# A change to a kernel

A Trainium2 kernel in raw Bass for eight cores. Each change is traced through the code before it is run; then its result is given, and at the end why.

## The inputs

From the reference program:

~~~python
D_MODEL = 1024
BATCH = 8
SEQ = 4096
DEPTH = 1
HEAD_DIM = 64
MIX_WIDTH = D_MODEL
ATTN_WIDTH = MIX_WIDTH // 2
SGU_WIDTH = MIX_WIDTH - ATTN_WIDTH
N_Q_HEADS = ATTN_WIDTH // HEAD_DIM
N_KV_HEADS = 2
Q_PER_KV = N_Q_HEADS // N_KV_HEADS
KV_WIDTH = N_KV_HEADS * HEAD_DIM
N_SGU_HEADS = 8
SGU_HEAD_DIM = SGU_WIDTH // N_SGU_HEADS
WINDOW = 128
BLOCK = 128
CHUNK = 128
NORM_EPS = 1e-5
NEG_INF = -1e30
SPLIT_SIZES = (ATTN_WIDTH, KV_WIDTH, KV_WIDTH, ATTN_WIDTH, SGU_WIDTH, SGU_WIDTH, SGU_WIDTH)
IN_WIDTH = sum(SPLIT_SIZES)
kernel_name = "hybrid_swa_sink_gmlp_parallel_heads"
def setup_inputs(seed: int = 0) -> dict:
    key = jax.random.key(seed)
    ks = jax.random.split(key, 12)
    f32 = jnp.float32
    x = jax.random.normal(ks[0], (BATCH, SEQ, D_MODEL), f32)
    norm_g = 1.0 + 0.02 * jax.random.normal(ks[1], (DEPTH, D_MODEL), f32)
    w_in = jax.random.normal(ks[2], (DEPTH, D_MODEL, IN_WIDTH), f32) * D_MODEL ** -0.5
    b_in = 0.02 * jax.random.normal(ks[3], (DEPTH, IN_WIDTH), f32)
    attn_sinks = 0.5 * jax.random.normal(ks[4], (DEPTH, N_Q_HEADS), f32)
    sgu_ln_g = 1.0 + 0.02 * jax.random.normal(ks[5], (DEPTH, SGU_WIDTH), f32)
    sgu_ln_b = 0.02 * jax.random.normal(ks[6], (DEPTH, SGU_WIDTH), f32)
    sgu_w = jax.random.normal(ks[7], (DEPTH, N_SGU_HEADS, CHUNK, CHUNK), f32) * CHUNK ** -0.5
    sgu_b = 1.0 + 0.02 * jax.random.normal(ks[8], (DEPTH, N_SGU_HEADS, CHUNK), f32)
    w_out = jax.random.normal(ks[9], (DEPTH, MIX_WIDTH, D_MODEL), f32) * MIX_WIDTH ** -0.5
    b_out = 0.02 * jax.random.normal(ks[10], (DEPTH, D_MODEL), f32)
    final_norm_g = 1.0 + 0.02 * jax.random.normal(ks[11], (D_MODEL,), f32)
    return {"x": x, "norm_g": norm_g, "w_in": w_in, "b_in": b_in,
            "attn_sinks": attn_sinks, "sgu_ln_g": sgu_ln_g, "sgu_ln_b": sgu_ln_b,
            "sgu_w": sgu_w, "sgu_b": sgu_b, "w_out": w_out, "b_out": b_out,
            "final_norm_g": final_norm_g}
~~~

## The kernel

This version passes the check below. Parts that the changes do not touch are left out, as marked.

~~~python
from contextlib import ExitStack
import itertools
import numpy as np
import ml_dtypes
import concourse.bass as bass
import concourse.mybir as mybir
from concourse.bass_utils import run_bass_kernel_spmd
F32 = mybir.dt.float32
BF16 = mybir.dt.bfloat16
AF = mybir.ActivationFunctionType
ALU = mybir.AluOpType
D = 1024
T = 4096
NCORES = 8
NT = T // 128
NS = T // 512
EPS = 1e-5
NCB = 22
CB_U, CB_VS, CB_ZS, CB_ZA, CB_Q, CB_K, CB_V = 0, 4, 8, 12, 16, 20, 21
# ... lines 20 to 26 left out
LAST_PARTS = (512, 384, 128)
def build_program():
# ... lines 29 to 45 left out
    def out_rows(n):
        return out_d[n * 128:(n + 1) * 128, :]
    with ExitStack() as es:
        def sb(name, shape, dt):
            return es.enter_context(nc.sbuf_tensor(name, list(shape), dt))
        def sem(name):
            return es.enter_context(nc.semaphore(name))
        w_all = sb("w_all", [128, NCB, 8, 128], BF16)
        w_out = sb("w_out_bf", [128, 8, D], BF16)
        xa = sb("xa", [128, 4, D], F32)
        xe = sb("xe", [128, 4, D], F32)
        xn = sb("xn", [128, 3, D], BF16)
# ... lines 58 to 66 left out
        PT = sb("PT", [128, 2, 1536], BF16)
        ET = sb("ET", [128, 2, 1536], BF16)
        LR = sb("LR", [128, 2, 512], F32)
# ... lines 70 to 76 stand in the diff
        WT = sb("WT_bf", [128, 8, 128], BF16)
        Cmat = sb("Cmat", [128, 4, 128], F32)
        pa = sb("pack_a_sb", [128, PA_W], F32)
        pb = sb("pack_b_sb", [128, PB_W], F32)
        bout = sb("bout_sb", [128, D], F32)
        gf = sb("gf_sb", [128, D], F32)
        nh = sb("neghalf", [128, 4], F32)
        eps_t = sb("eps_t", [128, 1], F32)
        dmy = sb("dmy", [128, 32], F32)
        st_ss = sb("st_ss", [128, 2, 4], F32)
        st_ms = sb("st_ms", [128, 2, 4], F32)
# ... lines 88 to 92 left out
        st_fs = sb("st_fs", [128, 4], F32)
        st_fm = sb("st_fm", [128, 4], F32)
        st_fr = sb("st_fr", [128, 4], F32)
# ... lines 96 to 98 left out
        ident = pa[:, PA_ID:PA_W].bitcast(BF16)
        sinks = pb[:, PB_SINK:PB_SINK + 4]
        lnb, lng = pb[:, PB_LNB:PB_LNB + 4], pb[:, PB_LNG:PB_LNG + 4]
# ... lines 102 to 107 stand in the diff
        s_sc, s_pv, s_et, s_ln, s_er = sem("s_sc"), sem("s_pv"), sem("s_et"), sem("s_ln"), sem("s_er")
        s_mk, s_fd, s_za, s_ma, s_ms = sem("s_mk"), sem("s_fd"), sem("s_za"), sem("s_ma"), sem("s_ms")
        s_uz, s_gv, s_bn, s_mv, s_ve, s_lr, s_vl = (sem(n) for n in ("s_uz", "s_gv", "s_bn", "s_mv", "s_ve", "s_lr", "s_vl"))
# ... lines 111 to 117 stand in the diff
        d_xt = [sem(f"d_xt{i}") for i in range(4)]
        d_wo = [sem(f"d_wo{i}") for i in range(8)]
        d_pa, d_pb, d_bvs, d_wT, d_bsB, d_bout, d_gf = (sem(n) for n in ("d_pa", "d_pb", "d_bvs", "d_wT", "d_bsB", "d_bout", "d_gf"))
        d_o = [sem(f"d_o{i}") for i in range(4)]
        d_end, d_end0 = [sem(f"d_end{i}") for i in range(1, 5)], sem("d_end0")
        at, used = {}, [0] * 8
        def bank(b):
            return pp[:, b, :]
        def stage(cb):
            i = cb % 8
            return xe[:, i, :] if i < 4 else mix32[:, (i - 4) * D:(i - 3) * D]
        def landed(cb):
            i = cb % 8
            return (d_xe[i] if i < 4 else d_mx[i - 4]), 16 * (cb // 8 + 1)
        def converted(cb):
            if cb in POOL_W:
                return s_wp, POOL_W.index(cb) + 1
# ... lines 135 to 143 left out
        def tensor(e):
            issued = {"scores": 0, "products": 0}
            def banks_free(banks):
                for b in banks:
                    if used[b]:
                        e.wait_ge(done[b], used[b])
            def take(name, b):
                used[b] += 1
                at[name] = (b, used[b])
                if used[b] > 1:
                    e.wait_ge(done[b], used[b] - 1)
# ... lines 155 to 175 left out
            def need_xT(st, tt):
                if st < 2:
                    b, k = at["T", st, tt]
                    e.wait_ge(done[b], k)
# ... lines 180 to 278 left out
            def mix(st, jj, b):
                take((f"mix{jj}", st), b)
                if jj == 0:
                    e.wait_ge(s_vl, 4 * st + 4)
                for pc in range(4):
                    for hh in range(2):
                        i = e.matmul(bank(b)[hh * 64:(hh + 1) * 64, pc * 128:(pc + 1) * 128], lhsT=vln[:, pc, (2 * jj + hh) * 64:(2 * jj + hh + 1) * 64],
                                     rhs=WT[:, 2 * jj + hh, :], start=(pc == 0), stop=True, skip_group_check=True)
                i.then_inc(full[b], 1)
# ... lines 288 to 306 left out
            def half_out(n, hf, b):
                out(n, hf, b, 512 * hf, 512)
# ... lines 309 to 380 left out
            for st in range(1, NS - 1):
# ... lines 382 to 391 left out
                mix(st, 0, 7)
                if st > 1:
                    fm("q1", x1, CB_Q + 1, 6)
                    fm("q2", x1, CB_Q + 2, 0)
# ... lines 396 to 416 stand in the diff
                mix(st, 3, 7)
                half_out(o + 3, 1, 6)
                fm("u0", x1, CB_U, 0)
                fm("u1", x1, CB_U + 1, 1)
                vs(x1, 0, 7)
                fm("u2", x1, CB_U + 2, 2)
                vs(x1, 1, 3)
                fm("u3", x1, CB_U + 3, 6)
# ... lines 425 to 434 left out
            st, o = NS - 1, 4 * (NS - 2)
            n = 4 * st
            half_out(o, 0, 6)
            scores(n + 1)
            products(n)
# ... lines 440 to 461 stand in the diff
            out(n + 3, 0, 0, 0, 512)
            out(n + 3, 1, 7, 512, 384)
            out(n + 3, 2, 6, 896, 128)
        def scalar(e):
            warmed = itertools.count(1)
# ... lines 467 to 470 left out
            def into_junk(which):
                if squared["last"]:
                    e.wait_ge(s_sqx if squared["last"] == "x" else s_sqo, squared[squared["last"]])
                squared[which] += 1
                squared["last"] = which
            def square_x(st, tt):
                e.wait_ge(d_xa[tt], 16 * (st + 1))
                into_junk("x")
                e.activation(out=junk[:], in_=xa[:, tt, :], func=AF.Square, accum_out=st_ss[:, st % 2, tt:tt + 1]).then_inc(s_sqx, 1)
            def scale_x(tt):
                e.wait_ge(s_rsx, rsx_of(0, tt))
                if tt == 3:
                    b, k = at["T", 0, 0]
                    e.wait_ge(full[b], k)
                e.activation(out=xn[:, tt % 3, :], in_=xa[:, tt, :], func=AF.Copy, scale=st_rs[:, 0, tt:tt + 1]).then_inc(s_xna, 1)
            def copy_T(st, tt):
                b, k = at["T", st, tt]
                e.wait_ge(full[b], k)
                e.activation(out=wide(st, tt), in_=bank(b).bitcast(BF16).rearrange("p (c t) -> p c t", c=8), func=AF.Copy).then_inc(done[b], 1)
            def fm(name, st, cb, dst, func):
                b, k = at[name, st]
                e.wait_ge(full[b], k)
                e.activation(out=dst, in_=bank(b), func=func, bias=bias_fm[:, cb:cb + 1]).then_inc(done[b], 1)
# ... lines 494 to 498 left out
            def gelu_u(st, c):
                if st:
                    e.wait_ge(s_ms, 4 * (st - 1) + c + 1)
                fm(f"u{c}", st, CB_U + c, uT[:, c, :], AF.Gelu)
            def gelu_vs(st, tt):
                b, k = at[f"vs{tt}", st]
                e.wait_ge(done[b], k)
                vb = tt
                e.activation(out=vs_f[:, vb, :], in_=vs_f[:, vb, :], func=AF.Gelu).then_inc(s_gv, 1)
            def silu_zs(st, c):
                if st:
                    e.wait_ge(s_uz, 4 * (st - 1) + c + 1)
                fm(f"zs{c}", st, CB_ZS + c, zsT[:, c, :], AF.Silu)
            def silu_za(st, c):
                if st and c == 0:
                    e.wait_ge(s_za, 4 * st)
                fm(f"za{c}", st, CB_ZA + c, zaT[:, c, :], AF.Silu)
            def exp_s(n):
# ... lines 517 to 519 left out
                e.activation(out=ET[:, n % 2, :].rearrange("p (g b) -> p g b", g=2),
                             in_=pp[:, S_BANK:S_BANK + 4, :].rearrange("p (g a) b -> p g (a b)", g=2)[:, :, 0:768], func=AF.Exp,
                             scale=0.125).then_inc(s_et, 1)
            def inverse(n):
                lb = n % 2
                e.wait_ge(s_pv, n + 1)
                if n > 1:
                    e.wait_ge(s_ma, n - 1)
                for c in range(4):
                    i = e.activation(out=LR[:, lb, c * 128:(c + 1) * 128].rearrange("p (h q) -> p h q", h=2),
                                     in_=pp[:, V_BANK:V_BANK + 2, 256 + c * 64:256 + (c + 1) * 64], func=AF.Ln, bias=esink[:, c:c + 1])
                i.then_inc(s_ln, 1)
                e.wait_ge(s_ln, n + 1)
                e.activation(out=LR[:, lb, :], in_=LR[:, lb, :], func=AF.Exp, scale=-1.0).then_inc(s_er, 1)
            def square_o(n, buf):
                for hf in range(2):
                    b, k = at[f"o{hf}", n]
                    e.wait_ge(done[b], k)
                into_junk("o")
                e.activation(out=junk[:], in_=buf[:, n % 4, :], func=AF.Square, accum_out=st_fs[:, n % 4:n % 4 + 1]).then_inc(s_sqo, 1)
# ... lines 540 to 587 left out
            square_x(2, 0)
            square_x(2, 1)
            inverse(2)
            square_x(2, 2)
            square_x(2, 3)
            inverse(3)
# ... lines 594 to 600 left out
            gelu_u(1, 3)
            gelu_vs(1, 3)
            warm(AF.Silu)
# ... lines 604 to 617 stand in the diff
                    q(x1, 1)
                exp_s(n + 1)
                inverse(n)
# ... lines 621 to 648 stand in the diff
                gelu_u(x1, 3)
# ... lines 650 to 691 stand in the diff
            for i, (c0, width) in enumerate(((0, 512), (512, 384))):
                b, k = at[f"o{i}", LAST]
# ... lines 694 to 707 stand in the diff
                e.wait_ge(s, v)
                e.tensor_tensor(out=w_all[:, cb, :, :], in0=stage(cb).rearrange("p (k c) -> p k c", k=8),
                                in1=gcol.unsqueeze(2).to_broadcast([128, 8, 128]), op=ALU.mult).then_inc(s_wd, 1)
            def scale_x(st, tt):
                e.wait_ge(s_rsx, rsx_of(st, tt))
                if st:
                    ot, ow = (st, 0) if tt == 3 else (st - 1, tt or 3)
                    if ot > 1:
                        e.wait_ge(d_xt[ow], 16 * (ot - 1))
                    else:
                        b, k = at["T", ot, ow]
                        e.wait_ge(full[b], k)
                e.tensor_scalar(out=xn[:, tt % 3, :], in0=xa[:, tt, :], scalar1=st_rs[:, st % 2, tt:tt + 1], scalar2=None,
                                op0=ALU.mult).then_inc(s_xnd, 1)
            def copy_T(st, tt):
                b, k = at["T", st, tt]
                e.wait_ge(full[b], k)
                e.tensor_copy(out=wide(st, tt), in_=bank(b).bitcast(BF16).rearrange("p (c t) -> p c t", c=8)).then_inc(done[b], 1)
            def q(st, c):
                b, k = at[f"q{c}", st]
                e.wait_ge(full[b], k)
                e.tensor_scalar(out=qT[:, st % 2, c, :], in0=bank(b), scalar1=bias_fm[:, CB_Q + c:CB_Q + c + 1], scalar2=None,
                                op0=ALU.add).then_inc(done[b], 1)
            def v(st):
# ... lines 732 to 734 left out
                e.tensor_tensor(out=v_r[:, ks:ks + 4, :], in0=bank(b).rearrange("p (a c) -> p a c", a=4),
                                in1=bv_bc.unsqueeze(1).to_broadcast([128, 4, 128]), op=ALU.add).then_inc(done[b], 1)
            def vs_bias(st, tt):
# ... lines 738 to 741 left out
                e.tensor_tensor(out=vs_f[:, tt, :], in0=bank(b), in1=bvs[:], op=ALU.add).then_inc(done[b], 1)
# ... lines 743 to 750 left out
            def vs_norm(st, tt):
# ... lines 752 to 756 left out
                e.tensor_scalar(out=vln[:, tt, :], in0=vs_f[:, t % 4, :], scalar1=st_mv[:, t % 4, 0:1], scalar2=st_lr[:, t % 4:t % 4 + 1],
                                op0=ALU.subtract, op1=ALU.mult).then_inc(s_vl, 1)
            def gate(st, c):
                b, k = at[f"u{c}", st]
                e.wait_ge(done[b], k)
                b, k = at[f"zs{c}", st]
                e.wait_ge(done[b], k)
                e.tensor_tensor(out=uT[:, c, :], in0=uT[:, c, :], in1=zsT[:, c, :], op=ALU.mult).then_inc(s_uz, 1)
            def mixed(st, jj):
                b, k = at[f"mix{jj}", st]
                t = 4 * st + jj
                e.wait_ge(full[b], k)
                if t > 1:
                    e.wait_ge(s_ms, t - 1)
                e.scalar_tensor_tensor(out=sgt[:, jj % 2, :].rearrange("p (c t) -> p c t", c=4), in0=bank(b).rearrange("p (c t) -> p c t", c=4),
                                       scalar=lng[:, jj:jj + 1], in1=Cmat[:, jj, :].unsqueeze(1).to_broadcast([128, 4, 128]),
                                       op0=ALU.mult, op1=ALU.add).then_inc(done[b], 1)
            def mask(n):
                e.wait_ge(s_et, n + 1)
                if n > 1:
                    e.wait_ge(s_pv, n - 1)
                to, of = (t[:, n % 2, :].rearrange("p (i c q) -> p i c q", i=6, c=4) for t in (PT, ET))
                m = mask6.rearrange("p (i q) -> p i q", i=6).unsqueeze(2).to_broadcast([128, 6, 4, 64])
                e.tensor_tensor(out=to, in0=of, in1=m, op=ALU.mult).then_inc(s_mk, 1)
            def fold(n):
                e.wait_ge(s_mk, n + 1)
                for rows, where in ((slice(64, 128), BLK_X), (slice(0, 64), BLK_Y)):
                    to, z = (t[rows, n % 2, :].rearrange("p (i q) -> p i q", i=6) for t in (ET, PT))
                    pick, rest = (slice(w[0], w[1] + 1, w[1] - w[0]) for w in (where, BLK_Z))
                    e.tensor_tensor(out=to[:, pick], in0=z[:, pick], in1=z[:, rest], op=ALU.add).then_inc(s_fd, 1)
            def gated(n):
                st, j, lb = n // 4, n % 4, n % 2
                e.wait_ge(s_za, n + 1)
                if st > 1 and j == 0:
                    b, k = at["o1", 4 * (st - 2) + 3]
                    e.wait_ge(full[b], k)
                e.tensor_tensor(out=mixT[:, st % 2, 0:4, j * 128:(j + 1) * 128].rearrange("p c (h q) -> p h c q", h=2),
                                in0=pp[:, V_BANK:V_BANK + 2, 0:256].rearrange("p h (c q) -> p h c q", c=4),
# ... lines 795 to 802 stand in the diff
            def halves(n, hf):
                residual(n, hf, xe if n < NT - 4 else xa, 512 * hf, 512)
            def with_bias(n):
                if n < NT - 4:
                    e.wait_ge(d_xe[n % 4], 48 + 16 * (n // 4 + 1))
                    if n == 0:
                        e.wait_ge(d_bout, 16)
# ... lines 810 to 822 stand in the diff
                        b, k = at[f"za{c}", 0]
                        e.wait_ge(done[b], k)
                e.wait_ge(s_er, n + 1)
                e.tensor_tensor(out=LR[:, n % 2, :].rearrange("p (c q) -> p c q", c=4), in0=LR[:, n % 2, :].rearrange("p (c q) -> p c q", c=4),
                                in1=zaT[:, :, n * 128:(n + 1) * 128], op=ALU.mult).then_inc(s_za, 1)
            def WT_bf():
                e.wait_ge(d_wT, 16)
                e.wait_ge(d_pb, 16)
                e.tensor_tensor(out=WT[:], in0=stage_wT, in1=mask_c.unsqueeze(1).to_broadcast([128, 8, 128]), op=ALU.mult).then_inc(s_WT, 1)
            def Cmat_of():
                b, k = at["cmat"]
                e.wait_ge(d_bsB, 16)
                e.wait_ge(full[b], k)
                for jj in range(4):
                    i = e.scalar_tensor_tensor(out=Cmat[:, jj, :], in0=bank(b)[:, jj * 128:(jj + 1) * 128], scalar=lnb[:, jj:jj + 1],
                                               in1=Cmat[:, jj, :], op0=ALU.mult, op1=ALU.add)
                i.then_inc(done[b], 1)
# ... lines 840 to 930 left out
            scale_x(2, 3)
# ... lines 932 to 940 left out
            with_bias(0)
            with_bias(1)
            for st in range(1, NS - 1):
                n, o, x1 = 4 * st, 4 * (st - 1), st + 1
                more = st + 2 < NS
                q(x1, 0)
# ... lines 947 to 985 stand in the diff
                vs_aggr(x1, 0)
                vs_bias(x1, 1)
                normed(o + 3)
# ... lines 989 to 1002 stand in the diff
                vs_aggr(x1, 3)
                with_bias(n)
# ... lines 1005 to 1007 left out
                with_bias(n + 1)
                gate(x1, 2)
# ... lines 1010 to 1077 stand in the diff
                                   op0=ALU.mult, op1=ALU.mult).then_inc(s_yd, 1)
        def gpsimd(e):
            def convert(cb):
                s, v = landed(cb)
                e.wait_ge(s, v)
                e.tensor_tensor(out=w_all[:, cb, :, :], in0=stage(cb).rearrange("p (k c) -> p k c", k=8),
                                in1=gcol.unsqueeze(2).to_broadcast([128, 8, 128]), op=ALU.mult).then_inc(s_wp, 1)
            def rstd_x(st, a, b):
                e.wait_ge(s_sqx, 4 * st + b)
                par, k = st % 2, rsx_of(st, a)
                e.tensor_scalar(out=st_ms[:, par, a:b], in0=st_ss[:, par, a:b], scalar1=1.0 / D, scalar2=EPS, op0=ALU.mult,
                                op1=ALU.add).then_inc(s_msx, 1)
                e.wait_ge(s_msx, k)
                e.tensor_tensor(out=st_rs[:, par, a:b], in0=st_ms[:, par, a:b], in1=nh[:, 0:b - a], op=ALU.pow).then_inc(s_rsx, 1)
            def rstd_vs(st, tt):
# ... lines 1093 to 1095 left out
                e.tensor_scalar(out=st_ve[:, v:v + 1], in0=st_mv[:, v, 1:2], scalar1=1.0, scalar2=EPS, op0=ALU.mult,
                                op1=ALU.add).then_inc(s_ve, 1)
                e.wait_ge(s_ve, t + 1)
                e.tensor_tensor(out=st_lr[:, v:v + 1], in0=st_ve[:, v:v + 1], in1=nh[:, 0:1], op=ALU.pow).then_inc(s_lr, 1)
            def rstd_o(n):
                s = n % 4
                e.wait_ge(s_sqo, n + 1)
                e.tensor_scalar(out=st_fm[:, s:s + 1], in0=st_fs[:, s:s + 1], scalar1=1.0 / D, scalar2=EPS, op0=ALU.mult,
                                op1=ALU.add).then_inc(s_fm, 1)
                e.wait_ge(s_fm, n + 1)
                e.tensor_tensor(out=st_fr[:, s:s + 1], in0=st_fm[:, s:s + 1], in1=nh[:, 0:1], op=ALU.pow).then_inc(s_fr, 1)
            def sgu(st, jj):
                b, k = at[f"mix{jj}", st]
                if st > 1 and jj == 0:
                    ob, ok = at["o1", 4 * (st - 2) + 3]
                    e.wait_ge(full[ob], ok)
                e.wait_ge(s_uz, 4 * st + jj + 1)
                e.wait_ge(done[b], k)
                e.tensor_tensor(out=mixT[:, st % 2, 4 + jj, :], in0=sgt[:, jj % 2, :], in1=uT[:, jj, :], op=ALU.mult).then_inc(s_ms, 1)
            def gates(n):
                st, j, lb = n // 4, n % 4, n % 2
                if j == 0:
                    for c in range(4):
                        b, k = at[f"za{c}", st]
                        e.wait_ge(done[b], k)
                e.wait_ge(s_er, n + 1)
                e.tensor_tensor(out=LR[:, lb, :].rearrange("p (c q) -> p c q", c=4), in0=LR[:, lb, :].rearrange("p (c q) -> p c q", c=4),
                                in1=zaT[:, :, j * 128:(j + 1) * 128], op=ALU.mult).then_inc(s_za, 1)
# ... lines 1124 to 1157 left out
            sgu(0, 0)
            sgu(0, 1)
            rstd_x(2, 0, 4)
            sgu(0, 2)
            sgu(0, 3)
            rstd_vs(1, 0)
            rstd_vs(1, 1)
            rstd_vs(1, 2)
# ... lines 1166 to 1183 stand in the diff
                rstd_vs(x1, 1)
                rstd_vs(x1, 2)
# ... lines 1186 to 1219 stand in the diff
                    s, v = (s_xnd, tt + 1) if st == 1 and tt < 2 else (s_xna, tt - 1) if st == 1 else (s_xnd, 3 + 4 * (st - 2) + tt)
                    e.wait_ge(s, v)
                e.dma_start(out=xa[:, tt, :], in_=x_rows(4 * st + tt)).then_inc(d_xa[tt], 16)
            def load_w(cb):
                if cb >= 8:
                    s, v = converted(cb - 8)
                    e.wait_ge(s, v)
                e.dma_start(out=stage(cb), in_=win_d[cb]).then_inc(landed(cb)[0], 16)
            def load_xe(n):
# ... lines 1229 to 1234 left out
                e.dma_start(out=xe[:, s, :], in_=x_rows(n)).then_inc(d_xe[s], 16)
            def turn(st, tt):
                if tt == 0:
                    b, k = at["v" if st == 2 else "za3", st - 2]
                    e.wait_ge(full[b], k)
                e.wait_ge(s_xnd, 3 + 4 * (st - 1) + tt)
                e.dma_start_transpose(out=wide(st, tt), in_=xn[:, tt % 3, :]).then_inc(d_xt[tt], 16)
            def store(n):
                e.wait_ge(s_y, n + 1)
                e.dma_start(out=out_rows(n), in_=xe[:, n % 4, :]).then_inc(d_o[n % 4], 16)
            for tt in range(4):
                load_x(0, tt)
            for cb in range(NCB):
# ... lines 1248 to 1250 left out
                if cb in X1_BEHIND:
                    load_x(1, X1_BEHIND.index(cb))
                if cb == 14:
# ... lines 1254 to 1257 left out
            e.dma_start(out=bout[:], in_=bout_d).then_inc(d_bout, 16)
# ... lines 1259 to 1261 left out
            e.dma_start(out=gf[:], in_=gf_d).then_inc(d_gf, 16)
            for tt in range(4):
                load_x(2, tt)
            load_xe(2)
            load_xe(3)
            for tt in range(4):
                turn(2, tt)
# ... lines 1269 to 1303 stand in the diff
                e.wait_ge(d_o[s], 16 * (NS - 1))
                e.wait_ge(d_end[s], 16)
            e.wait_ge(d_end0, 16)
# ... lines 1307 to 1313 left out
def _host_layout(inp):
# ... lines 1315 to 1318 left out
    cols = np.concatenate([np.arange(1280, 2816), 768 + hp, hp, np.arange(512, 768)])
    w_p = w_in[:, cols].reshape(8, 128, NCB, 128).transpose(2, 1, 0, 3).reshape(NCB, 128, D)
# ... lines 1321 to 1358 left out
~~~

## The check

Each version is built for the chip and then run in the instruction-level simulator with its race detector on. The run must end, and the outputs must be finite and agree with the reference within bounds. A version can fail by a data race, a semaphore race, a deadlock, NaN or inf, wrong values, a read of memory that it has not written, or a refusal by the build. The simulator fills memory that was never written with NaN and refuses most reads of bytes that still belong to an earlier tile.

## Change 1, to the kernel above

~~~diff
--- before.py
+++ after.py
@@ -70,7 +70,6 @@
         mixT = sb("mixT", [128, 2, 8, 512], BF16)
         sgt = sb("sgt", [128, 2, 512], F32)
         junk = sb("junk", [128, D], BF16)
-        last_y = sb("last_y", [128, LAST_PARTS[-1]], F32)
         ones64 = sb("ones64", [128, 64], BF16)
         esink = sb("esink", [128, 4], F32)
         bvs = sb("bvs_sb", [128, 512], F32)
@@ -102,6 +101,7 @@
         bv_bc = pb[:, PB_BV:PB_BV + 128]
         mask6, mask_c = pb[:, PB_MK:PB_MC].bitcast(BF16), pb[:, PB_MC:PB_W].bitcast(BF16)
         mix32 = mixT[:].bitcast(F32).rearrange("p a b c -> p (a b c)")
+        last_x, last_y = sgt[:, 0, :], sgt[:, 1, 0:LAST_PARTS[-1]]
         stage_wT = LR[:].rearrange("p a (h t) -> p (a h) t", t=128)
         full = [sem(f"full{b}") for b in range(8)]
         done = [sem(f"done{b}") for b in range(8)]
@@ -111,7 +111,7 @@
         s_sqx, s_msx, s_rsx, s_xna, s_xnd = (sem(n) for n in ("s_sqx", "s_msx", "s_rsx", "s_xna", "s_xnd"))
         s_bo, s_sqo, s_fm, s_fr, s_y, s_yd, s_yl = (sem(n) for n in ("s_bo", "s_sqo", "s_fm", "s_fr", "s_y", "s_yd", "s_yl"))
         s_wd, s_wp, s_init, s_zero, s_WT, s_es, s_cm = (sem(n) for n in ("s_wd", "s_wp", "s_init", "s_zero", "s_WT", "s_es", "s_cm"))
-        s_gfm, s_root, s_end, s_lasty = sem("s_gfm"), sem("s_root"), sem("s_end"), sem("s_lasty")
+        s_gfm, s_root, s_end, s_lasty, s_bl = sem("s_gfm"), sem("s_root"), sem("s_end"), sem("s_lasty"), sem("s_bl")
         d_xa = [sem(f"d_xa{i}") for i in range(4)]
         d_xe = [sem(f"d_xe{i}") for i in range(4)]
         d_mx = [sem(f"d_mx{i}") for i in range(4)]
@@ -396,21 +396,21 @@
                 if st == 1:
                     for k in range(8):
                         e.wait_ge(d_wo[k], 16)
-                half_out(o, 0, 0 if st == 1 else 7)
+                half_out(o, 0, 1)
                 half_out(o, 1, 6)
                 scores(n + 2)
                 products(n + 1)
                 mix(st, 1, 7)
                 fm("q3", x1, CB_Q + 3, 6)
                 fm("k", x1, CB_K, 0)
-                half_out(o + 1, 0, 7)
+                half_out(o + 1, 0, 1)
                 half_out(o + 1, 1, 6)
                 scores(n + 3)
                 products(n + 2)
                 mix(st, 2, 7)
                 values(x1, 6)
                 half_out(o + 2, 0, 0)
-                half_out(o + 2, 1, 7)
+                half_out(o + 2, 1, 1)
                 half_out(o + 3, 0, 6)
                 scores(n + 4)
                 products(n + 3)
@@ -440,22 +440,22 @@
             mix(st, 0, 7)
             half_out(o, 1, 6)
             half_out(o + 1, 0, 0)
+            mix(st, 1, 7)
             half_out(o + 1, 1, 6)
             scores(n + 2)
             products(n + 1)
-            mix(st, 1, 7)
+            mix(st, 2, 7)
             half_out(o + 2, 0, 6)
-            mix(st, 2, 0)
-            half_out(o + 2, 1, 7)
+            half_out(o + 2, 1, 0)
+            mix(st, 3, 7)
             half_out(o + 3, 0, 6)
             scores(n + 3)
             products(n + 2)
-            mix(st, 3, 7)
-            half_out(o + 3, 1, 6)
+            half_out(o + 3, 1, 7)
             half_out(n, 0, 0)
-            half_out(n, 1, 7)
-            half_out(n + 1, 0, 6)
+            half_out(n, 1, 6)
             products(n + 3)
+            half_out(n + 1, 0, 7)
             half_out(n + 1, 1, 1)
             half_out(n + 2, 0, 2)
             half_out(n + 2, 1, 3)
@@ -604,14 +604,18 @@
             silu_zs(1, 0)
             silu_zs(1, 1)
             silu_zs(1, 2)
+            square_x(3, 0)
             silu_zs(1, 3)
+            square_x(3, 1)
             silu_za(1, 0)
             silu_za(1, 1)
+            square_x(3, 2)
             silu_za(1, 2)
             silu_za(1, 3)
+            square_x(3, 3)
             for st in range(1, NS - 1):
                 n, o, x1 = 4 * st, 4 * (st - 1), st + 1
-                more = st + 2 < NS
+                more = st + 3 < NS
                 warm(AF.Exp)
                 if st == 1:
                     exp_s(n)
@@ -621,28 +625,21 @@
                 if st > 1:
                     q(x1, 1)
                 q(x1, 2)
-                if more:
-                    square_x(st + 2, 0)
-                    square_x(st + 2, 1)
                 exp_s(n + 2)
                 inverse(n + 1)
                 q(x1, 3)
                 square_o(o, xe)
                 k(x1)
-                if more:
-                    square_x(st + 2, 2)
                 exp_s(n + 3)
                 inverse(n + 2)
-                if more:
-                    square_x(st + 2, 3)
                 square_o(o + 1, xe)
                 exp_s(n + 4)
                 inverse(n + 3)
+                square_o(o + 2, xe)
                 warm(AF.Gelu)
-                square_o(o + 2, xe)
                 gelu_u(x1, 0)
+                square_o(o + 3, xe)
                 gelu_u(x1, 1)
-                square_o(o + 3, xe)
                 gelu_vs(x1, 0)
                 gelu_u(x1, 2)
                 gelu_vs(x1, 1)
@@ -650,42 +647,45 @@
                 gelu_vs(x1, 2)
                 gelu_vs(x1, 3)
                 warm(AF.Silu)
-                for c in range(4):
-                    silu_zs(x1, c)
-                for c in range(4):
-                    silu_za(x1, c)
+                silu_zs(x1, 0)
+                silu_zs(x1, 1)
+                if more:
+                    square_x(st + 3, 0)
+                silu_zs(x1, 2)
+                if more:
+                    square_x(st + 3, 1)
+                silu_zs(x1, 3)
+                if more:
+                    square_x(st + 3, 2)
+                silu_za(x1, 0)
+                silu_za(x1, 1)
+                if more:
+                    square_x(st + 3, 3)
+                silu_za(x1, 2)
+                silu_za(x1, 3)
             st, o = NS - 1, 4 * (NS - 2)
             n = 4 * st
             warm(AF.Exp)
             exp_s(n + 1)
             inverse(n)
+            square_o(o, xe)
             exp_s(n + 2)
             inverse(n + 1)
-            square_o(o, xe)
             square_o(o + 1, xe)
             exp_s(n + 3)
             inverse(n + 2)
             square_o(o + 2, xe)
             square_o(o + 3, xe)
+            inverse(n + 3)
             square_o(n, xa)
-            inverse(n + 3)
             tail_scalar(e, square_o)
-        def root(e, s, sq, bias, count):
+        def root(e, s, sq, bias):
             e.activation(out=st_fr[:, s:s + 1], in_=sq, func=AF.Ln, scale=1.0 / D, bias=bias).then_inc(s_root, 1)
-            e.wait_ge(s_root, 2 * count - 1)
+            e.wait_ge(s_root, 1)
             e.activation(out=st_fr[:, s:s + 1], in_=st_fr[:, s:s + 1], func=AF.Exp, scale=-0.5).then_inc(s_root, 1)
-        def scaled(n):
-            cb = CB_U + 2 * (NT - 1 - n)
-            return w_all[:, cb:cb + 2, :, :].rearrange("p a k c -> p (a k c)").bitcast(F32)
         LAST = NT - 1
         def tail_scalar(e, square_o):
-            e.wait_ge(s_sqo, NT - 3)
-            root(e, 0, st_fs[:, 0:1], eps_t[:, 0:1], 1)
             square_o(NT - 3, xa)
-            e.wait_ge(s_sqo, NT - 2)
-            root(e, 1, st_fs[:, 1:2], eps_t[:, 0:1], 2)
-            e.wait_ge(s_gfm, 1)
-            e.activation(out=scaled(NT - 4), in_=scaled(NT - 4), func=AF.Copy, scale=st_fr[:, 0:1]).then_inc(s_yl, 1)
             square_o(NT - 2, xa)
             par = LAST % 2
             e.wait_ge(s_sqo, NT - 1)
@@ -694,14 +694,17 @@
                 e.wait_ge(done[b], k)
                 e.activation(out=junk[:, c0:c0 + width], in_=xa[:, 3, c0:c0 + width], func=AF.Square,
                              accum_out=st_ms[:, par, i:i + 1]).then_inc(s_sqo, 1)
+            e.wait_ge(s_gfm, 1)
+            e.wait_ge(s_fr, NT - 2)
+            e.activation(out=xa[:, 1, :], in_=xa[:, 1, :], func=AF.Copy, scale=st_fr[:, 1:2]).then_inc(s_yl, 1)
             e.wait_ge(s_sqo, NT + 1)
-            e.wait_ge(s_end, 3)
-            root(e, 3, st_ms[:, par, 1:2], st_fm[:, 3:4], 3)
-            e.wait_ge(s_gfm, 4)
-            e.wait_ge(s_root, 6)
-            e.activation(out=scaled(LAST)[:, 0:512], in_=scaled(LAST)[:, 0:512], func=AF.Copy, scale=st_fr[:, 3:4]).then_inc(s_yl, 1)
+            e.wait_ge(s_end, 2)
+            root(e, 3, st_ms[:, par, 1:2], st_fm[:, 3:4])
+            e.wait_ge(s_gfm, 2)
+            e.wait_ge(s_root, 2)
+            e.activation(out=last_x, in_=last_x, func=AF.Copy, scale=st_fr[:, 3:4]).then_inc(s_yl, 1)
             e.wait_ge(s_yl, 2)
-            e.dma_start(out=out_rows(LAST)[:, 0:512], in_=scaled(LAST)[:, 0:512]).then_inc(d_end0, 16)
+            e.dma_start(out=out_rows(LAST)[:, 0:512], in_=last_x).then_inc(d_end0, 16)
         def vector(e):
             def convert(cb):
                 s, v = landed(cb)
@@ -795,8 +798,10 @@
                                 in1=LR[:, lb, :].rearrange("p (c h q) -> p h c q", c=4, h=2), op=ALU.mult).then_inc(s_ma, 1)
             def residual(n, hf, buf, c0, width):
                 b, k = at[f"o{hf}", n]
-                if hf == 0:
+                if hf == 0 and n < NT - 4:
                     e.wait_ge(s_bo, n + 1)
+                elif hf == 0:
+                    e.wait_ge(s_bl, n - NT + 5)
                 e.wait_ge(full[b], k)
                 e.tensor_tensor(out=buf[:, n % 4, c0:c0 + width], in0=bank(b)[:, 0:width], in1=buf[:, n % 4, c0:c0 + width],
                                 op=ALU.add).then_inc(done[b], 1)
@@ -810,13 +815,17 @@
                     e.tensor_tensor(out=xe[:, n % 4, :], in0=xe[:, n % 4, :], in1=bout[:], op=ALU.add).then_inc(s_bo, 1)
                 else:
                     e.wait_ge(s_xnd, 3 + n - 4)
-                    e.tensor_tensor(out=xa[:, n % 4, :], in0=xa[:, n % 4, :], in1=bout[:], op=ALU.add).then_inc(s_bo, 1)
+                    e.tensor_tensor(out=xa[:, n % 4, :], in0=xa[:, n % 4, :], in1=bout[:], op=ALU.add).then_inc(s_bl, 1)
             def normed(n):
                 if n == 0:
                     e.wait_ge(d_gf, 16)
                 e.wait_ge(s_fr, n + 1)
                 e.scalar_tensor_tensor(out=xe[:, n % 4, :], in0=xe[:, n % 4, :], scalar=st_fr[:, n % 4:n % 4 + 1], in1=gf[:],
                                        op0=ALU.mult, op1=ALU.mult).then_inc(s_y, 1)
+            def normed_last(n):
+                e.wait_ge(s_fr, n + 1)
+                e.scalar_tensor_tensor(out=xa[:, n % 4, :], in0=xa[:, n % 4, :], scalar=st_fr[:, n % 4:n % 4 + 1], in1=gf[:],
+                                       op0=ALU.mult, op1=ALU.mult).then_inc(s_yd, 1)
             def gates(n):
                 if n == 0:
                     for c in range(4):
@@ -947,39 +956,52 @@
                 if st == 1:
                     mask(n)
                     fold(n)
-                mixed(st, 0)
                 mask(n + 1)
                 fold(n + 1)
+                mixed(st, 0)
+                if more:
+                    scale_x(st + 2, 0)
+                else:
+                    with_bias(n + 4)
                 gated(n)
                 halves(o, 0)
+                if more:
+                    scale_x(st + 2, 1)
+                else:
+                    with_bias(n + 4 + 1)
                 halves(o, 1)
-                mixed(st, 1)
-                mask(n + 2)
-                fold(n + 2)
                 if st == 1:
                     with_bias(2)
                     with_bias(3)
+                mask(n + 2)
+                fold(n + 2)
+                mixed(st, 1)
+                if more:
+                    scale_x(st + 2, 2)
+                else:
+                    with_bias(n + 4 + 2)
+                gated(n + 1)
                 halves(o + 1, 0)
-                gated(n + 1)
+                if more:
+                    scale_x(st + 2, 3)
+                else:
+                    with_bias(n + 4 + 3)
                 halves(o + 1, 1)
-                mixed(st, 2)
                 mask(n + 3)
                 fold(n + 3)
+                mixed(st, 2)
                 v(x1)
-                normed(o)
                 gated(n + 2)
                 halves(o + 2, 0)
                 halves(o + 2, 1)
                 halves(o + 3, 0)
-                mixed(st, 3)
+                normed(o)
                 mask(n + 4)
                 fold(n + 4)
+                mixed(st, 3)
                 halves(o + 3, 1)
                 normed(o + 1)
                 gated(n + 3)
-                if more:
-                    scale_x(st + 2, 0)
-                    scale_x(st + 2, 1)
                 vs_bias(x1, 0)
                 normed(o + 2)
                 vs_stats(x1, 0)
@@ -989,14 +1011,10 @@
                 vs_norm(x1, 0)
                 vs_stats(x1, 1)
                 vs_aggr(x1, 1)
-                if more:
-                    scale_x(st + 2, 2)
                 vs_bias(x1, 2)
                 vs_norm(x1, 1)
                 vs_stats(x1, 2)
                 vs_aggr(x1, 2)
-                if more:
-                    scale_x(st + 2, 3)
                 vs_bias(x1, 3)
                 vs_norm(x1, 2)
                 vs_stats(x1, 3)
@@ -1010,68 +1028,60 @@
                 with_bias(n + 2)
                 gate(x1, 3)
                 with_bias(n + 3)
-                if st == NS - 2:
-                    for m in range(4):
-                        with_bias(n + 4 + m)
             st, o = NS - 1, 4 * (NS - 2)
             n = 4 * st
             halves(o, 0)
+            mask(n + 1)
+            fold(n + 1)
             mixed(st, 0)
-            mask(n + 1)
             halves(o, 1)
-            fold(n + 1)
+            gated(n)
             halves(o + 1, 0)
-            gated(n)
+            mixed(st, 1)
             halves(o + 1, 1)
-            mixed(st, 1)
             mask(n + 2)
+            fold(n + 2)
+            gated(n + 1)
             mixed(st, 2)
             halves(o + 2, 0)
-            fold(n + 2)
+            normed(o)
             halves(o + 2, 1)
-            gated(n + 1)
+            mixed(st, 3)
             halves(o + 3, 0)
-            mixed(st, 3)
             mask(n + 3)
             fold(n + 3)
+            normed(o + 1)
+            gated(n + 2)
             halves(o + 3, 1)
-            normed(o)
             halves(n, 0)
-            gated(n + 2)
+            normed(o + 2)
             halves(n, 1)
-            normed(o + 1)
             halves(n + 1, 0)
-            normed(o + 2)
+            normed(o + 3)
             halves(n + 1, 1)
-            normed(o + 3)
             gated(n + 3)
             halves(n + 2, 0)
+            normed_last(n)
             halves(n + 2, 1)
-            e.wait_ge(s_gfm, 2)
-            e.wait_ge(s_root, 4)
-            e.tensor_scalar(out=scaled(n + 1), in0=scaled(n + 1), scalar1=st_fr[:, 1:2], scalar2=None, op0=ALU.mult).then_inc(s_yd, 1)
             residual(n + 3, 0, xa, 0, 512)
-            e.wait_ge(s_sqo, NT - 1)
-            e.tensor_scalar(out=st_fm[:, 2:3], in0=st_fs[:, 2:3], scalar1=1.0 / D, scalar2=EPS, op0=ALU.mult, op1=ALU.add).then_inc(s_end, 1)
             residual(n + 3, 1, xa, 512, 384)
-            e.wait_ge(s_sqo, NT)
             par = LAST % 2
-            e.tensor_scalar(out=st_fm[:, 3:4], in0=st_ms[:, par, 0:1], scalar1=1.0 / D, scalar2=EPS, op0=ALU.mult, op1=ALU.add).then_inc(s_end, 1)
             b, k = at["o2", LAST]
             width = LAST_PARTS[2]
             e.wait_ge(full[b], k)
-            e.tensor_tensor(out=last_y[:], in0=bank(b)[:, 0:width], in1=xa[:, 3, D - width:], op=ALU.add).then_inc(s_lasty, 1)
+            e.wait_ge(s_ms, NT)
+            e.tensor_tensor(out=last_y, in0=bank(b)[:, 0:width], in1=xa[:, 3, D - width:], op=ALU.add).then_inc(s_lasty, 1)
             e.tensor_tensor(out=bank(b)[:, 0:width], in0=bank(b)[:, 0:width], in1=xa[:, 3, D - width:], op=ALU.add).then_inc(s_lasty, 1)
             e.wait_ge(s_lasty, 2)
-            e.scalar_tensor_tensor(out=bank(b)[:, width:2 * width], in0=bank(b)[:, 0:width], scalar=1.0 / D, in1=last_y[:], op0=ALU.mult,
+            e.scalar_tensor_tensor(out=bank(b)[:, width:2 * width], in0=bank(b)[:, 0:width], scalar=1.0 / D, in1=last_y, op0=ALU.mult,
                                    op1=ALU.mult, accum_out=st_ms[:, par, 2:3]).then_inc(s_lasty, 1)
-            e.wait_ge(s_end, 2)
+            e.wait_ge(s_sqo, NT + 1)
+            e.tensor_scalar(out=st_fm[:, 3:4], in0=st_ms[:, par, 0:1], scalar1=1.0 / D, scalar2=EPS, op0=ALU.mult, op1=ALU.add).then_inc(s_end, 1)
+            e.wait_ge(s_end, 1)
             e.wait_ge(s_lasty, 3)
             e.tensor_tensor(out=st_fm[:, 3:4], in0=st_fm[:, 3:4], in1=st_ms[:, par, 2:3], op=ALU.add).then_inc(s_end, 1)
-            e.wait_ge(s_gfm, 3)
-            e.wait_ge(s_fr, NT - 3)
-            e.tensor_scalar(out=scaled(n + 2), in0=scaled(n + 2), scalar1=st_fr[:, 2:3], scalar2=None, op0=ALU.mult).then_inc(s_yd, 1)
-            e.wait_ge(s_root, 6)
+            normed_last(n + 2)
+            e.wait_ge(s_root, 2)
             e.scalar_tensor_tensor(out=xa[:, 3, 512:D - width], in0=xa[:, 3, 512:D - width], scalar=st_fr[:, 3:4], in1=gf[:, 512:D - width],
                                    op0=ALU.mult, op1=ALU.mult).then_inc(s_yd, 1)
             e.scalar_tensor_tensor(out=xa[:, 3, D - width:], in0=bank(b)[:, 0:width], scalar=st_fr[:, 3:4], in1=gf[:, D - width:],
@@ -1166,18 +1176,18 @@
             rstd_vs(1, 3)
             for st in range(1, NS - 1):
                 n, o, x1 = 4 * st, 4 * (st - 1), st + 1
-                sgu(st, 0)
-                gates(n)
-                sgu(st, 1)
-                gates(n + 1)
-                rstd_o(o)
-                sgu(st, 2)
-                gates(n + 2)
-                rstd_o(o + 1)
-                sgu(st, 3)
                 if st + 2 < NS:
                     rstd_x(st + 2, 0, 4)
+                gates(n)
+                sgu(st, 0)
+                gates(n + 1)
+                sgu(st, 1)
+                rstd_o(o)
+                gates(n + 2)
+                sgu(st, 2)
+                rstd_o(o + 1)
                 gates(n + 3)
+                sgu(st, 3)
                 rstd_o(o + 2)
                 rstd_o(o + 3)
                 rstd_vs(x1, 0)
@@ -1186,34 +1196,26 @@
                 rstd_vs(x1, 3)
             st, o = NS - 1, 4 * (NS - 2)
             n = 4 * st
+            gates(n)
             sgu(st, 0)
-            gates(n)
             sgu(st, 1)
             gates(n + 1)
+            rstd_o(o)
             sgu(st, 2)
-            rstd_o(o)
             sgu(st, 3)
             rstd_o(o + 1)
             gates(n + 2)
             rstd_o(o + 2)
             rstd_o(o + 3)
-            def times_gf(m, hf):
-                b, k = at[f"o{hf}", m]
-                cols = slice(hf * 512, (hf + 1) * 512)
-                e.wait_ge(done[b], k)
-                i = e.tensor_tensor(out=scaled(m)[:, cols], in0=xa[:, m % 4, cols], in1=gf[:, cols], op=ALU.mult)
-                if hf or m == LAST:
-                    i.then_inc(s_gfm, 1)
-            times_gf(n, 0)
-            times_gf(n, 1)
-            times_gf(n + 1, 0)
             gates(n + 3)
-            times_gf(n + 1, 1)
-            times_gf(n + 2, 0)
-            times_gf(n + 2, 1)
-            e.wait_ge(s_end, 1)
-            e.tensor_tensor(out=st_fr[:, 2:3], in0=st_fm[:, 2:3], in1=nh[:, 0:1], op=ALU.pow).then_inc(s_fr, 1)
-            times_gf(LAST, 0)
+            rstd_o(n)
+            rstd_o(n + 1)
+            e.tensor_tensor(out=xa[:, 1, :], in0=xa[:, 1, :], in1=gf[:], op=ALU.mult).then_inc(s_gfm, 1)
+            b, k = at["o0", LAST]
+            e.wait_ge(done[b], k)
+            e.wait_ge(s_ms, NT)
+            e.tensor_tensor(out=last_x, in0=xa[:, 3, 0:512], in1=gf[:, 0:512], op=ALU.mult).then_inc(s_gfm, 1)
+            rstd_o(n + 2)
         def sync(e):
             def load_x(st, tt):
                 if st:
@@ -1269,35 +1271,30 @@
                 load_x(3, tt)
             for st in range(1, NS - 1):
                 n, o = 4 * st, 4 * (st - 1)
+                if st + 2 < NS:
+                    for tt in range(4):
+                        turn(st + 2, tt)
+                        if st + 3 < NS:
+                            load_x(st + 3, tt)
                 store(o)
                 store(o + 1)
                 load_xe(n)
-                if st + 2 < NS:
-                    turn(st + 2, 0)
-                    turn(st + 2, 1)
                 store(o + 2)
                 load_xe(n + 1)
-                if st + 2 < NS:
-                    turn(st + 2, 2)
                 store(o + 3)
-                if st + 2 < NS:
-                    turn(st + 2, 3)
                 load_xe(n + 2)
                 load_xe(n + 3)
-                if st + 3 < NS:
-                    for tt in range(4):
-                        load_x(st + 3, tt)
             o, n = 4 * (NS - 2), 4 * (NS - 1)
             store(o)
             store(o + 1)
             store(o + 2)
             store(o + 3)
+            e.wait_ge(s_yd, 1)
+            e.dma_start(out=out_rows(n), in_=xa[:, 0, :]).then_inc(d_end[0], 16)
             e.wait_ge(s_yl, 1)
-            e.dma_start(out=out_rows(n), in_=scaled(n)).then_inc(d_end[0], 16)
-            e.wait_ge(s_yd, 1)
-            e.dma_start(out=out_rows(n + 1), in_=scaled(n + 1)).then_inc(d_end[1], 16)
+            e.dma_start(out=out_rows(n + 1), in_=xa[:, 1, :]).then_inc(d_end[1], 16)
             e.wait_ge(s_yd, 2)
-            e.dma_start(out=out_rows(n + 2), in_=scaled(n + 2)).then_inc(d_end[2], 16)
+            e.dma_start(out=out_rows(n + 2), in_=xa[:, 2, :]).then_inc(d_end[2], 16)
             e.wait_ge(s_yd, 4)
             e.dma_start(out=out_rows(LAST)[:, 512:], in_=xa[:, 3, 512:]).then_inc(d_end[3], 16)
             for s in range(4):
~~~

### Trace

1. Hunks, in order.
 - Buffers: `last_y` is dropped. `last_x`/`last_y` become views of `sgt` slots 0 and 1. Semaphore `s_bl` is new.
 - PE loop: `half_out` banks become 1 and 6. PE tail: mixes all use bank 7; outs use 6, 0, 7, 1, 2, 3.
 - Scalar: `square_x` runs one supertile earlier; `square_o` moves; the tail uses one `root`; row 29 and half of row 31 are scaled in place.
 - Vector: `residual` waits `s_bl` for rows 28–31; `scale_x(st+2)` or `with_bias(28..31)` moves up; `normed_last` is new; the tail is reordered.
 - GpSimd: `rstd_x` leads the loop, gates precede `sgu`, and `rstd_o(28..30)` replaces `times_gf`.
 - Sync: `turn` and `load_x` lead the loop; stores read `xa`.

2. Does `last_x` overwrite `sgt` that `sgu` still reads? `sgu` raises `s_ms` once per call, 4 × 8 = 32. Both the GpSimd product into `last_x` and the vector add into `last_y` sit behind `e.wait_ge(s_ms, NT)`, 32. `last_x` is 512 fp32 and `last_y` 128, within one slot each. The readers of `last_x` wait `s_gfm` 2, and `last_y` is read after `s_lasty` 2. Both views are written before any read under the new name.

3. Does `s_xnd` cover the early `with_bias(28..31)`? It has 2 increments for supertile 0, then 4 each: supertile 7 gives 27..30. `with_bias(28)` waits 3 + 28 − 4 = 27, which is `scale_x(7,0)`, run at st = 5. `square_x(7)` finished earlier, because `scale_x` waits `s_rsx`. At st = 6 these biases precede `with_bias(24..27)`, so one counter would miscount; `s_bl` is waited at n − 27, i.e. 1..4, while `s_bo` stays with rows 0..27.

4. Prefetch, first trip. `square_x(3,0)` now waits for `load_x(3,0)`, which waits `s_xnd` 7, `scale_x(2,0)`. Can scalar block vector ahead of that? Scalar has already passed `gelu_vs(1,3)`, at a point where `square_x(2,*)` is complete, and the rstd for 2 follows only `sgu(0,1)` on GpSimd. The vector lines around `scale_x(2,3)` are partly left out; its printed waits are `s_rsx` and `d_xt`, neither needing a later scalar silu. Nothing printed forms a cycle.
 - st = 1: GpSimd waits `s_sqx` 16, raised before the loop. `scale_x(3,0)` waits `d_xt[3]` 16; 1 and 2 wait their own lanes; 3 waits `d_xt[0]` 32, from `turn(3,0)`, issued as soon as `s_xnd` is 11. `load_x(4,tt)` waits 11 + tt, the same value as its `turn`.
 - st = 4 loads and squares 7; st = 5 scales and turns 7; st = 6 does neither. The limits `st + 3 < NS` and `st + 2 < NS` agree.

5. Does an earlier `turn(st+2)` overwrite a `wide` half still in use? `turn` waits `full` of `za3` of supertile st for tt 0, and the later turns follow on the queue. That group is issued in the preceding trip; its lines are left out, but the wait itself is unchanged. All transposes stay on the SP queue, so the two-stream corruption of the Trainium skill's "DMA: Bandwidth & Descriptors" does not arise. Two turns on one `d_xt` lane are separated: lane 0 by `scale_x(st+1,3)`, the others by the next supertile's `scale_x`.

6. Statistics reuse. `square_x(st+3)` writes `st_ss` of parity st + 1; its load waits `scale_x(st+2)`, which waits `s_rsx` of st + 2, after the rstd of st + 1 on GpSimd. `st_rs` follows the same chain.

7. PE loop, middle trip st = 3, n = 12, o = 8. `half_out(8,0,1)` enters bank 1, which `u1` already uses. `take` waits the bank's former user; the lines after `take` are left out, so the guard against unread scores is not visible, though `u1`, `q2` and `k` enter score banks by the same call. Vector runs mask 13, fold 13, mixed 0, scale, gated 12, halves(8,0). gated 12 needs gates 12, after `inverse(12)` and `products(12)`, both earlier. `scores(14)` needs bank 1 released by halves(8,0) and bank 0 by q2 on scalar, before `exp_s(14)`. `products(13)` needs fold 13, done. Then mix 1 needs bank 7 from mixed 0. The next groups repeat this: k in 0, halves(9,0) in 1, then 10 in 0 and 1, `values` in 6. GpSimd reaches gates 14 after `rstd_o(8)`, and `square_o(8)` precedes `exp_s(15)`. mixed 2 waits `s_ms` 13, `sgu(3,0)`, ahead of gates 13. No cycle.

8. Tail, n = 28. PE bank 6 alternates 24,0 / 24,1 / 25,1 / 26,0 / 27,0 / 28,1, each freed by vector in that order. Mixes in 7 are freed by mixed 0..3, then 27,1 and 29,0 use it. Bank 0 holds 25,0 / 26,1 / 28,0, the first two freed before `scores(30)` and `scores(31)`. Vector's gated 31 needs gates 31, behind `rstd_o(27)`, hence `square_o(27)`, hence halves(27,1), already earlier on vector; `inverse(31)` needs `products(31)`, after out 28. It is reachable. The last outs use banks 0, 7, 6, freed by halves(28,0), (29,0), (28,1).

9. Row 28: `normed_last` waits `s_fr` 29. `rstd_o(28)` writes `st_fr[0]` after `square_o(28)`, which waits halves(28,1), following `normed(24)`. normed(25) likewise precedes halves(29,1), and normed(26) precedes halves(30,1), for columns 1 and 2.
 Row 29: GpSimd multiplies `xa[1]` by `gf` after `rstd_o(29)` has waited `s_sqo` 30, so the square has read it. Scalar waits `s_gfm` 1 and `s_fr` 30 = NT − 2.
 Row 30: `rstd_o(30)` waits `s_sqo` 31; `normed_last` waits `s_fr` 31.

10. Row 31: scalar's two partial squares raise `s_sqo` to 33; vector waits 33, raises `s_end` 1, adds the third part for `s_end` 2, and only then enters `normed_last(30)`. `root` needs just `s_end` 2, so neither blocks the other. `s_root` is 1 then 2. `root` overwrites `st_fr[3]` after `normed(27)`, ordered through `s_end`. The sums are mean 0 + EPS + part 2 / D as bias, plus part 1 / D inside Ln: correct.

11. Outputs: `s_yd` goes 1 (row 28), 2 (row 30), 3 and 4 (row 31); `s_yl` goes 1 (row 29), 2. Sync waits 1, 1, 2, 4 for exactly those rows; `d_end0` covers the remainder. GpSimd operands are all SBUF, as the Trainium skill's "PSUM — Partial Sum Buffer" demands; the PSUM operations on VectorE have one PSUM input each.

12. No printed fault remains. The riskiest new accesses are the `sgt` views, closed by `e.wait_ge(s_ms, NT)`, and bank 1 among the scores, which rests on a partly unseen `take`. The forecast is a pass, with that guard the main reserve.

Verdict before the run: it passes the check (chance of passing: 82 in 100).

### Result

The version passed the check.

## Why change 1 passed

A near version failed with a data race:

~~~text
RaceCondition: Single-core race (core 0)
READ(xe) without proper synchronization with prior op WRITE(xe) which is DVE instruction #476, but this READ is only synchronized with DVE instructions through #475.
Prior Instruction I-6453 : DVE TensorTensor out=[dt.float32@xe_set:[[4096, 128], [1, 1024]]] in=[dt.float32@xe_set:[[4096, 128], [1, 1024]], dt.float32@bout_sb_set:[[1024, 128], [1, 1024]]] op=AluOpType.add  update:S[s_bo]++1
Current Instruction I-6476 : DVE TensorTensor out=[dt.float32@xe_set:[[4096, 128], [1, 512]]] in=[dt.float32@pp_set+3072:[[4096, 128], [1, 512]], dt.float32@xe_set:[[4096, 128], [1, 512]]] op=AluOpType.add  update:S[done6]++1
~~~

From that version to this one:

~~~diff
--- before.py
+++ after.py
@@ -112,5 +112,5 @@
         s_bo, s_sqo, s_fm, s_fr, s_y, s_yd, s_yl = (sem(n) for n in ("s_bo", "s_sqo", "s_fm", "s_fr", "s_y", "s_yd", "s_yl"))
         s_wd, s_wp, s_init, s_zero, s_WT, s_es, s_cm = (sem(n) for n in ("s_wd", "s_wp", "s_init", "s_zero", "s_WT", "s_es", "s_cm"))
-        s_gfm, s_root, s_end, s_lasty = sem("s_gfm"), sem("s_root"), sem("s_end"), sem("s_lasty")
+        s_gfm, s_root, s_end, s_lasty, s_bl = sem("s_gfm"), sem("s_root"), sem("s_end"), sem("s_lasty"), sem("s_bl")
         d_xa = [sem(f"d_xa{i}") for i in range(4)]
         d_xe = [sem(f"d_xe{i}") for i in range(4)]
@@ -799,6 +799,8 @@
             def residual(n, hf, buf, c0, width):
                 b, k = at[f"o{hf}", n]
-                if hf == 0:
+                if hf == 0 and n < NT - 4:
                     e.wait_ge(s_bo, n + 1)
+                elif hf == 0:
+                    e.wait_ge(s_bl, n - NT + 5)
                 e.wait_ge(full[b], k)
                 e.tensor_tensor(out=buf[:, n % 4, c0:c0 + width], in0=bank(b)[:, 0:width], in1=buf[:, n % 4, c0:c0 + width],
@@ -814,5 +816,5 @@
                 else:
                     e.wait_ge(s_xnd, 3 + n - 4)
-                    e.tensor_tensor(out=xa[:, n % 4, :], in0=xa[:, n % 4, :], in1=bout[:], op=ALU.add).then_inc(s_bo, 1)
+                    e.tensor_tensor(out=xa[:, n % 4, :], in0=xa[:, n % 4, :], in1=bout[:], op=ALU.add).then_inc(s_bl, 1)
             def normed(n):
                 if n == 0:
~~~

The change could most easily have broken on the bias counter. It moves `with_bias(n + 4)` to `with_bias(n + 4 + 3)` from the end of the last loop trip to earlier in the same trip, so at st = 6 rows 28 to 31 get their bias before rows 24 to 27. A semaphore counts increments, not rows; the code decides the case.

With one counter, `s_bo` stands at 24 before that trip, rows 28 to 31 take it to 28, and `with_bias(24)` makes 29. `e.wait_ge(s_bo, n + 1)` for row 24 asks for 25, which `with_bias(28)` already meets. The near run reports exactly this. I-6453 adds `bout` to `xe` slot 0 and increments `s_bo`; I-6476 reads that slot, with `pp_set+3072` (bank 6) and `done6`, which fits `halves(24, 0)`. The row numbers are derived, not in the message.

Here rows 28 to 31 increment `s_bl`, and `e.wait_ge(s_bl, n - NT + 5)` asks for 1 to 4. `s_bo` then counts rows 0 to 27 in order, so 25 is `with_bias(24)`. The kernel before the change had one counter but ran `with_bias(n + 4 + m)` after `with_bias(n + 3)`, in row order.

On a chip. No chip run of this version is shown, and a pass in the simulator leaves that open.

The trace in hindsight. The forecast was right, and step 3 decided it: "one counter would miscount", with `s_bl` waited at 1 to 4 and `s_bo` left to rows 0 to 27; those counts hold.

Step 1 is false in "`half_out` banks become 1 and 6": the altered loop lines all go to bank 1, the bank-6 lines are unchanged, and `half_out(o + 2, 0, 0)` keeps bank 0. Nothing later used it; step 7 has the banks right. Steps 2 to 12 recount correctly.

Steps 4, 5 and 7 leaned on left-out lines: parts of the prologue, the `za3` group, and the rest of `take`. The pass settles the doubt about bank 1 among the score banks for the simulator only.

To carry over. When a change moves an increment of a counting semaphore ahead of others on the same engine, list the increments in their new order and check that each waited count still means the producer it was written for.
